# A change to a kernel

A Trainium2 kernel in raw Bass. Each change is traced through the code before it is run; then its result is given, and at the end why.

## The inputs

From the reference program:

~~~python
D_MODEL = 2048
BATCH = 1
SEQ = 256
DEPTH = 1
N_ATTN_HEADS = 8
HEAD_DIM = 128
D_ATTN = N_ATTN_HEADS * HEAD_DIM
D_CONV = D_MODEL - D_ATTN
D_MIX = D_ATTN + D_CONV
D_IN = 3 * D_ATTN + 2 * D_CONV
DILATED_BRANCHES = ((128, 1), (512, 4), (2048, 16))
BLK = 128
CONV_WIDTH = 31
D_FF = ((-(-8 * D_MODEL // 3) + 255) // 256) * 256
D_PLE = 256
EPS = 1e-6
kernel_name = "hymba_dilated_attn_conformer_conv_hybrid"
_drawn_inputs = setup_inputs
def setup_inputs(seed: int = 0) -> dict:
    key = jax.random.key(seed)
    ks = jax.random.split(key, 20)
    def nrm(k, shape, scale):
        return jax.random.normal(k, shape, jnp.float32) * scale
    def gain(k, n):
        return 1.0 + 0.02 * jax.random.normal(k, (DEPTH, n), jnp.float32)
    return {
        "x": nrm(ks[0], (BATCH, SEQ, D_MODEL), 1.0),
        "p": nrm(ks[1], (DEPTH, BATCH, SEQ, D_PLE), 1.0),
        "g_mix": gain(ks[2], D_MODEL),
        "w_in": nrm(ks[3], (DEPTH, D_MODEL, D_IN), D_MODEL ** -0.5),
        "w_dw": nrm(ks[4], (DEPTH, CONV_WIDTH, 1, D_CONV), CONV_WIDTH ** -0.5),
        "b_dw": nrm(ks[5], (DEPTH, D_CONV), 0.02),
        "g_conv_ln": gain(ks[6], D_CONV),
        "b_conv_ln": nrm(ks[7], (DEPTH, D_CONV), 0.02),
        "w_out": nrm(ks[8], (DEPTH, D_MIX, D_MODEL), D_MIX ** -0.5),
        "g_ffn": gain(ks[9], D_MODEL),
        "w_gate": nrm(ks[10], (DEPTH, D_MODEL, D_FF), D_MODEL ** -0.5),
        "w_up": nrm(ks[11], (DEPTH, D_MODEL, D_FF), D_MODEL ** -0.5),
        "w_down": nrm(ks[12], (DEPTH, D_FF, D_MODEL), D_FF ** -0.5),
        "g_ple": gain(ks[13], D_MODEL),
        "w_pgate": nrm(ks[14], (DEPTH, D_MODEL, D_MODEL), D_MODEL ** -0.5),
        "b_pgate": nrm(ks[15], (DEPTH, D_MODEL), 0.02),
        "w_ple": nrm(ks[16], (DEPTH, D_PLE, D_MODEL), D_PLE ** -0.5),
        "g_final": 1.0 + 0.02 * jax.random.normal(ks[17], (D_MODEL,), jnp.float32),
    }
def setup_inputs(seed=0):
    import zlib
    import numpy as np
    out = dict(_drawn_inputs(seed))
    spreads = {}
    factors = {'g_mix': 5.547,
     'b_dw': 10.19,
     'g_conv_ln': 18.975,
     'b_conv_ln': 19.963,
     'g_ffn': 4.358,
     'g_ple': 64.0,
     'b_pgate': 64.0,
     'g_final': 8.0}
    for name, (base, spread) in spreads.items():
        noise = np.random.default_rng([zlib.crc32(name.encode()), seed]).standard_normal(out[name].shape)
        drawn = base * np.exp(spread * noise) if base else spread * noise
        out[name] = __import__('jax').numpy.asarray(drawn.astype(out[name].dtype))
    for name, factor in factors.items():
        out[name] = (out[name] * factor).astype(out[name].dtype)
    return out
~~~

## The kernel

This version passes the check below. Parts that the changes do not touch are left out, as marked.

~~~python
import concourse.bass as bass
from concourse import mybir
from contextlib import ExitStack
F32 = mybir.dt.float32
F32R = mybir.dt.float32r
I32 = mybir.dt.int32
ALU = mybir.AluOpType
ACT = mybir.ActivationFunctionType
AX = mybir.AxisListType
P = 128
T = 256
TT = T // P
D = 2048
KC = D // P
NP = 512
HEADS, DH = 8, 128
D_ATTN = HEADS * DH
D_CONV = D - D_ATTN
CC = D_CONV // P
TAPS = 31
PAD = TAPS - 1
D_FF = 5632
FP = D_FF // NP
D_PLE = 256
EPS = 1e-6
SCALE = float(DH) ** -0.5
NEG = -1e30
# ... lines 28 to 33 stand in the diff
FFN0 = WO_C + 16
LOOP0 = FFN0 + 16
LOOPS = FP - 1
PER_LOOP = 24
PLE0 = LOOP0 + PER_LOOP * LOOPS
# ... lines 39 to 41 left out
WARM_UPS = (6, 1, 3)
RAW = 4
SLOTS = 4
AHEAD = SLOTS
LAST = END - 8
LAST_PIECES = [(0, slice(0, NP)), (1, slice(0, NP // 2)), (1, slice(NP // 2, NP))]
# ... lines 48 to 58 left out
CONV_STEPS = [(18, 48), (48, 84)]
CONV_OPS = 4 * (TAPS - 1)
MEAN_AT, VAR_AT, SPREAD_AT = 85, 88, 89
G_MIX, G_FFN, G_PLE, B_DW, G_LN, B_LN, N_PAR = 0, 16, 32, 48, 56, 64, 72
def by_pool(m):
    return m < POOL_UNTIL and (m % 4 == 3 or m % 2 == 1 and m >= POOL_HALF)
def lo_count(m, it=0):
    return sum(by_pool(i) == by_pool(m) for i in range(m + 1)) + PER_LOOP * it
def taps_done(g, m):
    first, end = CONV_STEPS[g]
# ... lines 69 to 75 left out
def hybrid_decoder_layer(nc, x, p, g_mix, w_in, w_dw, b_dw, g_conv_ln, b_conv_ln, w_out, g_ffn,
                         w_gate, w_up, w_down, g_ple, w_pgate, b_pgate, w_ple, g_final, out):
    x_rows = x[0].rearrange("(t p) d -> p t d", p=P)
# ... lines 79 to 82 left out
    w_in_v, w_out_v, w_gate_v, w_up_v = by_rows(w_in), by_rows(w_out), by_rows(w_gate), by_rows(w_up)
    w_down_v, w_pgate_v, w_ple_v = by_rows(w_down), by_rows(w_pgate), by_rows(w_ple)
    with ExitStack() as ctx:
        def sb(name, shape, dt=F32):
            return ctx.enter_context(nc.sbuf_tensor(name, shape, dt))
        def sem(name):
            return ctx.enter_context(nc.semaphore(name))
        w_raw = sb("w_raw", [P, RAW, 4, NP])
        w_hi = sb("w_hi", [P, SLOTS, 2, NP], F32R)
        w_lo = sb("w_lo", [P, SLOTS, 2, NP], F32R)
        nT_hi = sb("nT_hi", [P, KC, T], F32R)
        nT_lo = sb("nT_lo", [P, KC, T], F32R)
        oT_hi = sb("oT_hi", [P, KC, T], F32R)
        oT_lo = sb("oT_lo", [P, KC, T], F32R)
        pleT_hi = sb("pleT_hi", [P, 2, T], F32R)
        pleT_lo = sb("pleT_lo", [P, 2, T], F32R)
        h = sb("h", [P, TT, D])
        ident = sb("ident", [P, P])
        mean_w = sb("mean_w", [P, P])
        par = sb("par", [P, N_PAR])
        taps = sb("taps", [P, CC, 32])
        rb = sb("rb", [P, T])
        count = sb("count", [P, 384])
# ... lines 106 to 137 left out
        p_raw = part(6384, TT, D_PLE)
        taps_raw = part(6896, D_CONV)
        par_raw = part(7920, P)
# ... lines 141 to 143 left out
        pw = part(2048, TT, D)
        b_rows = part(6144, D)
        gf_rows = part(8192, D)
        ps = [ctx.enter_context(nc.psum_tensor(f"ps{i}", [P, NP], F32)) for i in range(8)]
        LOW = [(ps[0], ps[1]), (ps[2], ps[3])]
        HIGH = [(ps[4], ps[5]), (ps[6], ps[7])]
        PLE_BANKS = [LOW[0], LOW[1], HIGH[1], LOW[0]]
        SCORES_BANK, LN_BANK = ps[4], ps[5]
        def values_bank(hd):
            return SCORES_BANK if hd in (5, 7) else ps[7]
        def conv_sum(c):
            if c < 6:
                bank = ps[4] if c < 2 else ps[5]
                return bank[:, (c % 2) * T:(c % 2 + 1) * T]
# ... lines 158 to 163 stand in the diff
        def slot_of(m):
            if LAST <= m < LAST + 4:
                return spare_hi[:, m - LAST], spare_lo[:, m - LAST]
            return w_hi[:, m % SLOTS], w_lo[:, m % SLOTS]
        def slot_free(engine, m, it=0):
            if LAST <= m < LAST + 4:
                engine.wait_ge(half_done, PG0)
            elif m >= LAST + 4:
                engine.wait_ge(half_done, m - 2 * SLOTS + 1)
# ... lines 173 to 179 stand in the diff
        hi_ready, lo_ready, lo_ready_pool = sem("hi_ready"), sem("lo_ready"), sem("lo_ready_pool")
        half_done = sem("half_done")
        panel_read = sem("panel_read")
        consts_ready, ident_ready, pad_ready, dist_ready = sem("consts_ready"), sem("ident_ready"), sem("pad_ready"), sem("dist_ready")
        par_turned, par_ready = sem("par_turned"), sem("par_ready")
        small_turned, taps_ready, pleT_hi_ready, pleT_ready = sem("small_turned"), sem("taps_ready"), sem("pleT_hi_ready"), sem("pleT_ready")
        mask_step = sem("mask_step")
        hT_done, nT_hi_ready, nT_ready = sem("hT_done"), sem("nT_hi_ready"), sem("nT_ready")
        sq_ready, sum_ready, msq_ready, rstd_ready = sem("sq_ready"), sem("sum_ready"), sem("msq_ready"), sem("rstd_ready")
        rb_spread, rb_ready, q_scale_ready = sem("rb_spread"), sem("rb_ready"), sem("q_scale_ready")
        gate_c_ready, u_ready = sem("gate_c_ready"), sem("u_ready")
        conv_step, tap0_ready, conv_added = sem("conv_step"), sem("tap0_ready"), sem("conv_added")
        mean_ready, centered, dev_squared, dev_added, var_ready = sem("mean_ready"), sem("centered"), sem("dev_squared"), sem("dev_added"), sem("var_ready")
        ln_spread, ln_scaled, ln_silu, convT_hi_ready, convT_ready = sem("ln_spread"), sem("ln_scaled"), sem("ln_silu"), sem("convT_hi_ready"), sem("convT_ready")
        scores_ready, masked_ready, ntop_ready, exp_ready = sem("scores_ready"), sem("masked_ready"), sem("ntop_ready"), sem("exp_ready")
        den_ready, rden_ready, prob_ready = sem("den_ready"), sem("rden_ready"), sem("prob_ready")
        probT_turned, probT_ready, o_done, oT_hi_ready, oT_ready = sem("probT_turned"), sem("probT_ready"), sem("o_done"), sem("oT_hi_ready"), sem("oT_ready")
        h_ready = sem("h_ready")
        table_loaded = sem("table_loaded")
        swish_ready, act_ready, actT_turned, actT_hi_ready, actT_ready = sem("swish_ready"), sem("act_ready"), sem("actT_turned"), sem("actT_hi_ready"), sem("actT_ready")
        pw_ready, gate_in, gate_p_ready, gated = sem("pw_ready"), sem("gate_in"), sem("gate_p_ready"), sem("gated")
        hg_ready, hg_last_ready, y_left_ready, y_right_ready, last_done = sem("hg_ready"), sem("hg_last_ready"), sem("y_left_ready"), sem("y_right_ready"), sem("last_done")
# ... lines 202 to 208 stand in the diff
                        sp.wait_ge(lo_ready, lo_count(last - 1))
# ... lines 210 to 231 stand in the diff
                        sp.dma_start(taps_raw[0:TAPS, :], w_dw[0, :, 0, :]).then_inc(small_loaded, 16)
                        sp.dma_start(p_raw[:, :, :], p_rows).then_inc(small_loaded, 16)
                    load(n, w_in_v[:, 4 * k:4 * k + 4, column:column + NP])
                    n += 1
            for blocks in ((0,), (1,), (2, 3)):
                for c in range(4):
                    for k in blocks:
                        load(n, w_out_v[:, 4 * k:4 * k + 4, c * NP:(c + 1) * NP])
                        n += 1
            for w in (w_gate_v, w_up_v):
                for k in range(4):
                    load(n, w[:, 4 * k:4 * k + 4, 0:NP])
                    n += 1
            sp.wait_ge(convT_ready, 2)
            sp.wait_ge(oT_ready, HEADS)
            sp.dma_start(b_rows, b_pgate[0].partition_broadcast(P)).then_inc(rows_loaded, 16)
            sp.dma_start(gf_rows, g_final.partition_broadcast(P)).then_inc(rows_loaded, 16)
# ... lines 249 to 255 left out
            for c in range(2):
                load(n, w_ple_v[:, :, 2 * c * NP:2 * (c + 1) * NP],
                     dst=w_raw[:, n % RAW].rearrange("p (k f) n -> p k (f n)", f=2))
# ... lines 259 to 266 left out
            for i, (t, right, cols) in enumerate(OUT_PIECES):
                sp.wait_ge(y_right_ready if right else y_left_ready, i // 2 + 1)
                sp.dma_start(out_rows[:, t, cols], h[:, t, cols]).then_inc(out_stored[i], 16)
            for stored in out_stored:
                sp.wait_ge(stored, 16)
        @block.gpsimd
        def _(pool):
            nc.gpsimd.memset(ident[:, :], 0.0).then_inc(ident_ready, 1)
# ... lines 275 to 277 left out
            nc.gpsimd.affine_select(out=ident[:, :], in_=ident[:, :], compare_op=ALU.not_equal, fill=1.0,
# ... lines 279 to 282 left out
            def root(norm, order, tiles=slice(0, TT)):
# ... lines 284 to 286 left out
                nc.gpsimd.tensor_tensor(rstd[:, norm, tiles], msq[:, norm, tiles], power[:, tiles], ALU.pow).then_inc(rstd_ready, 1)
            def split_lo(m):
                pool.wait_ge(hi_ready, m + 1)
                slot_free(pool, m)
                rows = slice(2 * (m % 2), 2 * (m % 2) + 2)
# ... lines 292 to 298 stand in the diff
                    nc.gpsimd.tensor_tensor(group_sum[:, :, :], conv[:, 0:2], conv[:, 2:4], ALU.add).then_inc(conv_added, 1)
                    pool.wait_ge(conv_added, 1)
                    nc.gpsimd.tensor_tensor(group_sum[:, 0], group_sum[:, 0], group_sum[:, 1], ALU.add).then_inc(conv_added, 1)
                if m == AHEAD + MEAN_AT - 2:
                    pool.wait_ge(conv_step, 2 * CONV_OPS)
# ... lines 304 to 306 left out
                if m == AHEAD + MEAN_AT + 2:
                    root(4, 1)
                if m == AHEAD + MEAN_AT:
# ... lines 310 to 319 left out
            for c in range(3):
                pool.wait_ge(sq_ready, 8 * 3 + 2 * (c + 1))
                for t in range(TT):
                    cols = slice(c * NP, (c + 1) * NP)
                    nc.gpsimd.tensor_tensor(h[:, t, cols], h[:, t, cols], gf_rows[:, cols], ALU.mult).then_inc(hg_ready, 1)
            for t in range(TT):
                root(3, 4 + t, slice(t, t + 1))
# ... lines 327 to 336 stand in the diff
            squares = [0]
            def sum_squares(norm, c):
                for t in range(TT):
                    square(norm, t, c, slice(c * NP, (c + 1) * NP))
            def square(norm, t, at, cols):
                if squares[0]:
                    sc.wait_ge(sq_ready, squares[0])
# ... lines 344 to 356 stand in the diff
                    sc.wait_ge(probT_turned, hd - 1)
                for lo, hi, t in ((0, P, 0), (P, 384, 1)):
                    ins = nc.scalar.activation(prob[:, hd % 2, lo:hi], masked[:, hd % 2, lo:hi], ACT.Exp,
                                               scale=q_scale[:, t:t + 1], bias=ntop[:, hd, t:t + 1])
                ins.then_inc(exp_ready, 1)
            def divide(hd):
                sc.wait_ge(rden_ready, hd + 1)
                for lo, hi, t in ((0, P, 0), (P, 384, 1)):
                    ins = nc.scalar.activation(prob[:, hd % 2, lo:hi], prob[:, hd % 2, lo:hi], ACT.Copy,
                                               scale=rden[:, hd, t:t + 1])
                ins.then_inc(prob_ready, 1)
            sc.dma_start(par_raw[0:KC, :], g_mix[0].rearrange("(r c) -> r c", c=P)).then_inc(par_loaded, 16)
# ... lines 369 to 380 stand in the diff
                if IN_PANELS[q] == "q1":
                    sc.wait_ge(scores_ready, 4)
                for b in range(2):
                    bank = pair_of(q)[b]
                    if kind == "v":
                        ins = nc.scalar.activation(v_sb[:, b, g * NP:(g + 1) * NP], bank[:, :], ACT.Copy, scale=rstd[:, 0, b:b + 1])
                    else:
# ... lines 388 to 401 stand in the diff
                for g in range(2):
                    if m == CONV_STEPS[g][0]:
                        sc.wait_ge(u_ready, g + 1)
                        sc.wait_ge(pad_ready, 1)
# ... lines 406 to 411 stand in the diff
                        ins.then_inc(tap0_ready, 1)
                    if m == 16 * (g + 1):
                        sc.wait_ge(panel_read, 2 * g + 2)
                        nc.scalar.activation(gate_c[:, :, :], gate_c[:, :, :], ACT.Sigmoid).then_inc(gate_c_ready, 1)
                for hd in range(HEADS):
# ... lines 417 to 420 left out
                    if m == TURN_AT[hd] + 1:
# ... lines 422 to 424 left out
                        nc.scalar.activation(probT[:, hd % 4], ps[6][:, 0:384], ACT.Copy).then_inc(probT_ready, 1)
                    if m == VALUES_AT[hd] + 1:
                        sc.wait_ge(o_done, hd + 1)
                        nc.scalar.activation(oT_hi[:, hd], values_bank(hd)[:, 0:T], ACT.Copy).then_inc(oT_hi_ready, 1)
# ... lines 429 to 438 left out
                if m in (SPREAD_AT + 1, SPREAD_AT + 2):
                    first = 4 * (m - SPREAD_AT - 1)
                    for c in range(first, first + 4):
                        if c % 2 == 0:
                            sc.wait_ge(ln_scaled, c // 2 + 1)
                        nc.scalar.activation(conv[:, c], conv[:, c], ACT.Silu, scale=par[:, G_LN + c:G_LN + c + 1],
                                             bias=par[:, B_LN + c:B_LN + c + 1]).then_inc(ln_silu, 1)
                if m == SPREAD_AT + 3:
                    for i in range(2):
                        sc.wait_ge(ln_silu, 4 * i + 4)
                        nc.scalar.activation(oT_hi[:, HEADS + 4 * i:HEADS + 4 * i + 4], conv[:, 4 * i:4 * i + 4],
                                             ACT.Copy).then_inc(convT_hi_ready, 1)
# ... lines 451 to 484 left out
            for m in range(PLE0, END):
                if m == PLE0 + 1:
                    act_hi(LOOPS)
                for c in {PLE0 + 1: (0,), PLE0 + 2: (1,), PLE0 + 4: (2, 3)}.get(m, ()):
                    sc.wait_ge(half_done, PLE0 + (2 if c < 2 else 4))
# ... lines 490 to 506 left out
            for i, (t, cols) in enumerate(LAST_PIECES):
# ... lines 508 to 510 left out
                square(3, t, 3 + cols.start * 2 // NP, slice(3 * NP + cols.start, 3 * NP + cols.stop))
                if cols.stop == NP:
                    sc.wait_ge(rstd_ready, 5 + t)
                    for tile, right, out_cols in OUT_PIECES:
                        if tile == t and right:
                            sc.wait_ge(hg_ready, 6)
                            sc.wait_ge(hg_last_ready, i + 1)
                            nc.scalar.activation(h[:, t, out_cols], h[:, t, out_cols], ACT.Identity,
                                                 scale=rstd[:, 3, t:t + 1]).then_inc(y_right_ready, 1)
        @block.vector
        def _(ve):
            def split_lo(m, it=0):
                ve.wait_ge(hi_ready, m + 1 + PER_LOOP * it)
                slot_free(ve, m, it)
# ... lines 525 to 539 stand in the diff
                ve.wait_ge(sum_ready, norm + 1)
                nc.vector.tensor_scalar(msq[:, norm], msq[:, norm], 1.0 / D, EPS, ALU.mult, ALU.add).then_inc(msq_ready, 1)
            def along_tokens(n):
                return rb[:, :].unsqueeze(1).broadcast_to([P, n, T])
            def add_panel(q, c, done, it=0):
                ve.wait_ge(half_done, done + PER_LOOP * it)
                for t in range(TT):
                    cols = slice(c * NP, (c + 1) * NP)
                    ins = nc.vector.tensor_tensor(h[:, t, cols], pair_of(q)[t][:, :], h[:, t, cols], ALU.add)
                ins.then_inc(panel_read, 1)
            def conv_ops(m):
                for g, (first, end) in enumerate(CONV_STEPS):
                    if first <= m < end:
                        for i in range(taps_done(g, m), taps_done(g, m + 1)):
# ... lines 554 to 558 left out
                            dst = conv[:, c] if tap == TAPS - 1 else conv_sum(c)
# ... lines 560 to 562 left out
            def mask_steps(m):
# ... lines 564 to 573 left out
                if m == 7:
                    ve.wait_ge(mask_step, 5)
                    nc.vector.scalar_tensor_tensor(count[:, :], dist, 0.0, branches, ALU.is_ge, ALU.mult).then_inc(mask_step, 1)
                    ve.wait_ge(mask_step, 6)
                    nc.vector.tensor_scalar(mask[:, :], count[:, :], 0.0, NEG, ALU.is_equal, ALU.mult).then_inc(mask_step, 1)
            def row_max(hd):
# ... lines 580 to 585 left out
                for lo, hi, t in ((0, P, 0), (P, 384, 1)):
                    ins = nc.vector.tensor_tensor_reduce(
                        out=masked[:, hd % 2, lo:hi], in0=SCORES_BANK[:, lo:hi], in1=mask[:, lo:hi],
                        scale=1.0, scalar=3 * NEG, op0=ALU.add, op1=ALU.max, accum_out=top[:, hd, t:t + 1])
                ins.then_inc(masked_ready, 1)
                ve.wait_ge(masked_ready, hd + 1)
                nc.vector.scalar_tensor_tensor(ntop[:, hd], top[:, hd], -1.0, q_scale[:, :], ALU.mult, ALU.mult).then_inc(ntop_ready, 1)
            def normalise(hd):
                ve.wait_ge(exp_ready, hd + 1)
                for lo, hi, t in ((0, P, 0), (P, 384, 1)):
                    ins = nc.vector.tensor_tensor_reduce(
                        out=prob[:, hd % 2, lo:hi], in0=prob[:, hd % 2, lo:hi], in1=count[:, lo:hi],
                        scale=1.0, scalar=0.0, op0=ALU.mult, op1=ALU.add, accum_out=den[:, hd, t:t + 1])
                ins.then_inc(den_ready, 1)
                ve.wait_ge(den_ready, hd + 1)
                nc.vector.reciprocal(rden[:, hd], den[:, hd]).then_inc(rden_ready, 1)
# ... lines 602 to 608 stand in the diff
                    ve.wait_ge(scores_ready, 4)
                if name == "cg1":
                    ve.wait_ge(u_ready, 1)
                for b in range(2):
                    dst = {"k": kT[:, 2 * b:2 * b + 2], "cg": gate_c[:, 2 * b:2 * b + 2],
                           "cv": u[:, 4 * g + 2 * b:4 * g + 2 * b + 2, PAD:PAD + T]}[kind]
                    ins = nc.vector.tensor_tensor(dst, pair_of(q)[b][:, :].rearrange("p (c t) -> p c t", c=2), along_tokens(2), ALU.mult)
                ins.then_inc(panel_read, 1)
# ... lines 617 to 648 stand in the diff
                for g in range(2):
                    if m == 16 * (g + 1) + 1:
                        ve.wait_ge(gate_c_ready, g + 1)
                        ve.wait_ge(panel_read, 2 * g + 2)
                        nc.vector.tensor_tensor(u[:, 4 * g:4 * g + 4, PAD:PAD + T], u[:, 4 * g:4 * g + 4, PAD:PAD + T],
                                                gate_c[:, :, :], ALU.mult).then_inc(u_ready, 1)
                for hd in range(HEADS):
# ... lines 656 to 659 left out
                    if m == VALUES_AT[hd] + (2 if hd < HEADS - 1 else 1):
                        ve.wait_ge(oT_hi_ready, hd + 1)
                        nc.vector.tensor_tensor(oT_lo[:, hd], values_bank(hd)[:, 0:T], oT_hi[:, hd].bitcast(F32), ALU.subtract).then_inc(oT_ready, 1)
# ... lines 663 to 675 left out
            def ln_steps(m):
                def wide(tokens):
                    return tokens.unsqueeze(1).broadcast_to([P, 2, T])
                if m == MEAN_AT:
                    ve.wait_ge(mean_ready, 1)
                    for i in range(4):
                        c = slice(2 * i, 2 * i + 2)
                        nc.vector.tensor_tensor(conv[:, c], conv[:, c], wide(LN_BANK[:, 0:T]), ALU.subtract).then_inc(centered, 1)
                if m == VAR_AT:
                    ve.wait_ge(var_ready, 1)
                    nc.vector.tensor_scalar(msq[:, 4], LN_BANK[:, 0:TT], EPS, None, ALU.add).then_inc(msq_ready, 1)
# ... lines 687 to 767 left out
            def last_gated(i):
# ... lines 769 to 771 left out
                nc.vector.tensor_tensor(gate_p[:, t, cols], gate_p[:, t, cols], pw[:, t, h_cols], ALU.mult).then_inc(gated, 1)
                ve.wait_ge(gated, 6 + i + 1)
                nc.vector.tensor_tensor(h[:, t, h_cols], h[:, t, h_cols], gate_p[:, t, cols], ALU.add).then_inc(h_ready, 1)
            def last_gain(i):
# ... lines 776 to 778 left out
                nc.vector.tensor_tensor(h[:, t, h_cols], h[:, t, h_cols], gf_rows[:, h_cols], ALU.mult).then_inc(hg_last_ready, 1)
            ve.wait_ge(h_ready, 3)
            for i, (t, cols) in enumerate(LAST_PIECES):
# ... lines 782 to 791 left out
                nc.vector.tensor_scalar(msq[:, 3, t:t + 1], msq[:, 3, t:t + 1], 1.0 / D, EPS, ALU.mult, ALU.add).then_inc(msq_ready, 1)
# ... lines 793 to 795 left out
                for tile, right, out_cols in OUT_PIECES:
                    if tile == t and not right:
                        nc.vector.tensor_scalar(h[:, t, out_cols], h[:, t, out_cols], rstd[:, 3, t:t + 1], None, ALU.mult).then_inc(y_left_ready, 1)
        @block.tensor
        def _(pe):
            def arrived(m, it=0):
                pe.wait_ge(lo_ready_pool if by_pool(m) else lo_ready, lo_count(m, it))
            def tokens_by_columns(m, banks, x_hi, x_lo, first, last, it=0):
                arrived(m, it)
                s = m % SLOTS
                for k in range(2):
                    for t in range(TT):
                        rows = slice(t * P, (t + 1) * P)
                        start, stop = first and k == 0, last and k == 1
                        nc.tensor.matmul(banks[t][:, :], x_hi[:, k, rows], w_hi[:, s, k], start=start, stop=False)
# ... lines 811 to 816 stand in the diff
                for k in range(2):
                    for c in range(4):
                        dst = banks[c // 2][:, (c % 2) * T:(c % 2 + 1) * T]
                        cols = slice(c * P, (c + 1) * P)
                        start, stop = first and k == 0 and c % 2 == 0, last and k == 1
                        nc.tensor.matmul(dst, w_hi[:, s, k, cols], x_hi[:, k], start=start, stop=False, skip_group_check=True)
                        nc.tensor.matmul(dst, w_hi[:, s, k, cols], x_lo[:, k], start=False, stop=False, skip_group_check=True)
                        ins = nc.tensor.matmul(dst, w_lo[:, s, k, cols], x_hi[:, k], start=False, stop=stop, skip_group_check=True)
                ins.then_inc(half_done, 1)
            def turn(src, c, banks, chunks=range(4)):
                for k in chunks:
                    for t in range(TT):
                        at = (k % 2) * T + t * P
                        ins = nc.tensor.transpose(banks[k // 2][:, at:at + P], src[:, t, c * NP + k * P:c * NP + (k + 1) * P], ident[:, :])
                return ins
            def turn_h(norm, c, banks):
                turn(h, c, banks).then_inc(hT_done, 1)
# ... lines 834 to 850 left out
            def values(hd):
# ... lines 852 to 859 left out
                cols = slice(hd * DH, (hd + 1) * DH)
# ... lines 861 to 863 left out
            def spread(norm, bank, at):
                for t in range(TT):
                    ins = nc.tensor.matmul(bank[:, at + t * P:at + (t + 1) * P], rstd[:, norm, t:t + 1].broadcast_to([P, P]),
                                           ident[:, :], start=True, stop=True)
                return ins
            def before(m):
# ... lines 870 to 908 stand in the diff
                    if m == TURN_AT[hd]:
                        turn_probs(hd)
                    if m == VALUES_AT[hd]:
                        values(hd)
                if m == MEAN_AT:
# ... lines 914 to 918 left out
                if m == VAR_AT:
                    pe.wait_ge(dev_added, 3)
                    for t in range(TT):
# ... lines 922 to 934 left out
                for c in range(4):
                    if m == WO_C + 4 * (c + 1) + 2:
                        pe.wait_ge(panel_read, Q_WO_C + c + 1)
                        pe.wait_ge(nT_ready, 4 + c)
                        turn_h(1, c, HIGH[0])
                    if m == FFN0 + 2 * c:
                        pe.wait_ge(nT_ready, 4 + c + 1)
            def turn_last(c):
                pe.wait_ge(panel_read, Q_DOWN_LAST + c + 1)
                if c:
                    pe.wait_ge(nT_ready, 8 + c)
                else:
                    pe.wait_ge(pw_ready, 4)
                turn_h(2, c, LOW[0])
            def turn_act(j):
                pe.wait_ge(act_ready, j + 1)
                pe.wait_ge(panel_read, Q_DOWN - 1 + 4 * j)
                turn(act, 0, HIGH[0]).then_inc(actT_turned, 1)
            def warm_up(times):
                for _ in range(times):
                    nc.tensor.matmul(ps[7][:, 0:P], mean_w[:, :], mean_w[:, :], start=True, stop=True)
            pe.wait_ge(consts_ready, 1)
            warm_up(WARM_UPS[0])
            pe.wait_ge(ident_ready, 2)
            pe.wait_ge(par_loaded, 16)
# ... lines 960 to 967 stand in the diff
                product(m, pair_of(q), nT_hi[:, rows], nT_lo[:, rows], k == 0, k == 7)
            for q0, start, halves, k0 in ((Q_WO_A, WO_A, 2, 0), (Q_WO_B, WO_B, 2, 4), (Q_WO_C, WO_C, 4, HEADS)):
                for c in range(4):
                    for k in range(halves):
                        m = start + halves * c + k
# ... lines 973 to 975 left out
                        rows = slice(k0 + 2 * k, k0 + 2 * k + 2)
                        tokens_by_columns(m, pair_of(q0 + c), oT_hi[:, rows], oT_lo[:, rows], k == 0, k == halves - 1)
            for m in range(FFN0, LOOP0):
# ... lines 979 to 982 left out
                rows = slice(2 * k, 2 * k + 2)
                tokens_by_columns(m, LOW[(m - FFN0) // 8], nT_hi[:, rows], nT_lo[:, rows], k == 0, k == 7)
            with pe.Fori(0, LOOPS) as it:
                pe.wait_ge(swish_ready, it + 1)
                for k in range(8):
                    if k == 2:
                        turn_act(it)
                    rows = slice(2 * k, 2 * k + 2)
                    tokens_by_columns(LOOP0 + k, LOW[0], nT_hi[:, rows], nT_lo[:, rows], k == 0, k == 7, it)
                pe.wait_ge(act_ready, it + 1)
                for k in range(8):
                    rows = slice(2 * k, 2 * k + 2)
                    tokens_by_columns(LOOP0 + 8 + k, LOW[1], nT_hi[:, rows], nT_lo[:, rows], k == 0, k == 7, it)
                pe.wait_ge(actT_ready, it + 1)
                for c in range(4):
                    pe.wait_ge(panel_read, Q_DOWN + c - 1 + 4 * it)
                    for k in range(2):
                        rows = slice(2 * k, 2 * k + 2)
                        tokens_by_columns(LOOP0 + 16 + 2 * c + k, pair_of(Q_DOWN + c), oT_hi[:, rows], oT_lo[:, rows], k == 0, k == 1, it)
            for c in range(2):
# ... lines 1003 to 1007 left out
                for k in range(2):
                    m = PLE0 + 2 * c + k
                    arrived(m)
                    for f in range(2):
                        if c == 1 and k == 0 and f == 1:
                            pe.wait_ge(pw_ready, 1)
                        for t in range(TT):
                            rows = slice(t * P, (t + 1) * P)
                            dst = PLE_BANKS[2 * c + f][t][:, :]
# ... lines 1017 to 1021 left out
            for c in range(4):
# ... lines 1023 to 1025 left out
                for k in range(2):
                    if k == 0 and c >= 2:
                        turn_last(c - 2)
                    rows = slice(2 * k, 2 * k + 2)
                    tokens_by_columns(DOWN0 + 2 * c + k, pair_of(Q_DOWN_LAST + c), oT_hi[:, rows], oT_lo[:, rows], k == 0, k == 1)
            for c in range(3):
# ... lines 1032 to 1035 left out
                for k in range(8):
# ... lines 1037 to 1040 left out
                    rows = slice(2 * k, 2 * k + 2)
                    tokens_by_columns(PG0 + 8 * c + k, pair_of(Q_PG + c), nT_hi[:, rows], nT_lo[:, rows], k == 0, k == 7)
            pe.wait_ge(gate_in, 4)
            for i, (t, cols) in enumerate(LAST_PIECES):
                for m in range(LAST, END):
# ... lines 1046 to 1048 left out
                    for k in range(2):
                        row = 2 * (m - LAST) + k
                        dst, tok = last_banks[i][:, cols], slice(t * P, (t + 1) * P)
# ... lines 1052 to 1071 left out
~~~

## The check

Each version is built for the chip and then run in the instruction-level simulator with its race detector on. The run must end, and the outputs must be finite and agree with the reference within bounds. A version can fail by a data race, a semaphore race, a deadlock, NaN or inf, wrong values, a read of memory that it has not written, or a refusal by the build. The simulator fills memory that was never written with NaN and refuses most reads of bytes that still belong to an earlier tile.

## Change 1, to the kernel above

~~~diff
--- before.py
+++ after.py
@@ -28,6 +28,10 @@
 IN0 = 0
 IN_PANELS = ["cv0", "cg0", "cv1", "cg1", "q0", "k0", "v0", "q1", "k1", "v1"]
 IN_COLUMN = {"q": 0, "k": D_ATTN, "v": 2 * D_ATTN, "cv": 3 * D_ATTN, "cg": 3 * D_ATTN + D_CONV}
+PAIRED = 16
+VALUE_COLUMN, GATE_COLUMN = IN_COLUMN["cv"], IN_COLUMN["cg"]
+X_TURN_AT = {1: 2, 2: 5, 3: 9}
+SMALL_AT, RB_AT = 10, 15
 WO_A = IN0 + 8 * len(IN_PANELS)
 WO_B = WO_A + 8
 WO_C = WO_B + 8
@@ -158,6 +162,8 @@
             return conv[:, c]
         last_banks = [HIGH[1][0], HIGH[1][1], LOW[1][0]]
         def pair_of(q):
+            if q == 2:
+                return HIGH[1]
             return LOW[q % 2] if q < Q_DOWN else HIGH[q % 2]
         spare_hi = oT_hi[:, :, :].rearrange("p (s k a) t -> p s k (a t)", k=2, a=2)
         spare_lo = oT_lo[:, :, :].rearrange("p (s k a) t -> p s k (a t)", k=2, a=2)
@@ -173,7 +179,11 @@
             elif m >= SLOTS:
                 engine.wait_ge(half_done, m - SLOTS + 1 + PER_LOOP * it)
         raw_ready = [sem(f"raw_ready{i}") for i in range(RAW)]
-        raw_first, x_first, hT_first, nT_hi_first, nT_first = sem("raw_first"), sem("x_first"), sem("hT_first"), sem("nT_hi_first"), sem("nT_first")
+        raw_first = [sem(f"raw_first{i}") for i in range(4)]
+        raw_value = [sem(f"raw_value{i}") for i in range(RAW)]
+        raw_gate = [sem(f"raw_gate{i}") for i in range(RAW)]
+        x_first, hT_first, nT_hi_first, nT_first = sem("x_first"), sem("hT_first"), sem("nT_hi_first"), sem("nT_first")
+        hi_first, lo_first = sem("hi_first"), sem("lo_first")
         x_loaded = [sem(f"x_loaded{i}") for i in range(4)]
         par_loaded, small_loaded, rows_loaded = sem("par_loaded"), sem("small_loaded"), sem("rows_loaded")
         out_stored = [sem(f"out_stored{i}") for i in range(len(OUT_PIECES))]
@@ -202,7 +212,7 @@
         block = ctx.enter_context(nc.Block())
         @block.sync
         def _(sp):
-            def load(n, src, it=0, dst=None):
+            def slot_split(n, it=0):
                 if n >= RAW:
                     last = 2 * (n - RAW) + 1
                     if by_pool(last):
@@ -210,22 +220,33 @@
                         sp.wait_ge(lo_ready_pool, lo_count(last))
                     else:
                         sp.wait_ge(lo_ready, lo_count(last, it))
+            def load(n, src, it=0, dst=None):
+                slot_split(n, it)
                 sp.dma_start(w_raw[:, n % RAW] if dst is None else dst, src).then_inc(raw_ready[n % RAW], 16)
-            n = 0
-            for panel in IN_PANELS:
+            def load_x(at, count, x_sem):
+                sp.dma_start(h[:, :, at:at + count], x_rows[:, :, at:at + count]).then_inc(x_sem, 16)
+            def load_value(n):
+                slot_split(n)
+                sp.dma_start(w_raw[:, n % RAW, 0:2], w_in_v[:, 2 * n:2 * n + 2, VALUE_COLUMN:VALUE_COLUMN + NP]).then_inc(raw_value[n % RAW], 16)
+            def load_gate(n):
+                sp.dma_start(w_raw[:, n % RAW, 2:4], w_in_v[:, 2 * n:2 * n + 2, GATE_COLUMN:GATE_COLUMN + NP]).then_inc(raw_gate[n % RAW], 16)
+            load_x(0, NP // 2, x_first)
+            for i, column in enumerate((VALUE_COLUMN, VALUE_COLUMN, GATE_COLUMN, GATE_COLUMN)):
+                sp.dma_start(w_raw[:, 0, i], w_in_v[:, i % 2, column:column + NP]).then_inc(raw_first[i], 16)
+            load_x(NP // 2, NP // 2, x_loaded[0])
+            load_value(1)
+            load_x(NP, NP, x_loaded[1])
+            load_gate(1)
+            for n in range(2, PAIRED // 2):
+                load_value(n)
+                load_gate(n)
+                if n in (2, 4):
+                    load_x((n // 2 + 1) * NP, NP, x_loaded[n // 2 + 1])
+            n = PAIRED // 2
+            for panel in IN_PANELS[2:]:
                 column = IN_COLUMN[panel[:-1]] + NP * int(panel[-1])
                 for k in range(4):
-                    if n == 0:
-                        for rows, cols, x_sem, w_sem in ((slice(0, 2), slice(0, NP // 2), x_first, raw_first),
-                                                         (slice(2, 4), slice(NP // 2, NP), x_loaded[0], raw_ready[0])):
-                            sp.dma_start(h[:, :, cols], x_rows[:, :, cols]).then_inc(x_sem, 16)
-                            sp.dma_start(w_raw[:, 0, rows], w_in_v[:, rows, column:column + NP]).then_inc(w_sem, 16)
-                        n += 1
-                        continue
-                    if n < 4:
-                        cols = slice(n * NP, (n + 1) * NP)
-                        sp.dma_start(h[:, :, cols], x_rows[:, :, cols]).then_inc(x_loaded[n], 16)
-                    if n == 4:
+                    if n == PAIRED // 2:
                         for at, v, rows in ((G_FFN, g_ffn, KC), (G_PLE, g_ple, KC), (B_DW, b_dw, CC),
                                             (G_LN, g_conv_ln, CC), (B_LN, b_conv_ln, CC)):
                             sp.dma_start(par_raw[at:at + rows, :], v[0].rearrange("(r c) -> r c", c=P)).then_inc(small_loaded, 16)
@@ -292,7 +313,7 @@
                 nc.gpsimd.tensor_tensor(w_lo[:, m % SLOTS], w_raw[:, (m // 2) % RAW, rows],
                                         w_hi[:, m % SLOTS].bitcast(F32), ALU.subtract).then_inc(lo_ready_pool, 1)
             for m in filter(by_pool, range(POOL_UNTIL)):
-                if m == AHEAD + 7:
+                if m == AHEAD + 15:
                     root(0, 0)
                 if m == AHEAD + 51:
                     pool.wait_ge(conv_step, CONV_OPS)
@@ -327,10 +348,10 @@
         @block.scalar
         def _(sc):
             def split_hi(m, it=0):
-                if m == 0:
-                    sc.wait_ge(raw_first, 16)
+                if m < PAIRED:
+                    sc.wait_ge((raw_gate if m % 2 else raw_value)[(m // 2) % RAW], 16 * (m // 2 // RAW + 1) - (16 if m // 2 % RAW == 0 else 0))
                 else:
-                    sc.wait_ge(raw_ready[(m // 2) % RAW], 16 * (m // 2 // RAW + 1) + 48 * it)
+                    sc.wait_ge(raw_ready[(m // 2) % RAW], 16 * (m // 2 // RAW + 1 - PAIRED // 2 // RAW) + 48 * it)
                 slot_free(sc, m, it)
                 rows = slice(2 * (m % 2), 2 * (m % 2) + 2)
                 nc.scalar.activation(slot_of(m)[0], w_raw[:, (m // 2) % RAW, rows], ACT.Copy).then_inc(hi_ready, 1)
@@ -344,13 +365,20 @@
                 nc.scalar.activation(junk[:, 0:cols.stop - cols.start], h[:, t, cols], ACT.Square,
                                      accum_out=sq[:, norm, t, at:at + 1]).then_inc(sq_ready, 1)
                 squares[0] += 1
+            def split_hi_first(m, k):
+                sc.wait_ge(raw_first[2 * m + k], 16)
+                ins = nc.scalar.activation(w_hi[:, m, k], w_raw[:, 0, 2 * m + k], ACT.Copy)
+                ins.then_inc(hi_ready if k else hi_first, 1)
+            def gain_hi_first(k):
+                sc.wait_ge(hT_first, k + 1)
+                nc.scalar.activation(nT_hi[:, k], HIGH[k][0][:, 0:T], ACT.Identity,
+                                     scale=par[:, G_MIX + k:G_MIX + k + 1]).then_inc(nT_hi_first, 1)
             def gain_hi(norm, g_at, c, banks, chunks=range(4)):
-                first = chunks == range(2)
-                sc.wait_ge(hT_first if first else hT_done, 4 * norm + c + 1)
+                sc.wait_ge(hT_done, 4 * norm + c + 1)
                 for k in chunks:
                     ins = nc.scalar.activation(nT_hi[:, 4 * c + k], banks[k // 2][:, (k % 2) * T:(k % 2 + 1) * T],
                                                ACT.Identity, scale=par[:, g_at + 4 * c + k:g_at + 4 * c + k + 1])
-                ins.then_inc(nT_hi_first if first else nT_hi_ready, 1)
+                ins.then_inc(nT_hi_ready, 1)
             def exps(hd):
                 sc.wait_ge(ntop_ready, hd + 1)
                 if hd >= 2:
@@ -369,12 +397,14 @@
             sc.wait_ge(consts_ready, 2)
             nc.scalar.activation(warm[:, :], power[:, :], ACT.Copy).then_inc(table_loaded, 1)
             sc.wait_ge(par_ready, 1)
-            for m in range(AHEAD):
-                if m < 2:
-                    gain_hi(0, G_MIX, 0, HIGH[0], range(2 * m, 2 * m + 2))
+            for k in range(2):
+                gain_hi_first(k)
+                split_hi_first(0, k)
+            for k in range(2):
+                split_hi_first(1, k)
+            gain_hi(0, G_MIX, 0, HIGH[0], range(2, 4))
+            for m in range(2, AHEAD):
                 split_hi(m)
-                if m == 2:
-                    gain_hi(0, G_MIX, 1, HIGH[1])
             def take_panel(q):
                 kind, g = IN_PANELS[q][0], int(IN_PANELS[q][-1])
                 sc.wait_ge(half_done, 8 * (q + 1))
@@ -388,14 +418,16 @@
                         ins = nc.scalar.activation(qT[:, 2 * b:2 * b + 2], bank[:, :].rearrange("p (c t) -> p c t", c=2), ACT.Copy)
                 ins.then_inc(panel_read, 1)
             def step(m):
-                for c in range(2, 4):
-                    if m == 2 * c - 2:
+                for c in range(1, 4):
+                    if m == X_TURN_AT[c]:
                         gain_hi(0, G_MIX, c, HIGH[c % 2])
-                if m in (1, 3, 5, 6):
-                    sum_squares(0, m // 2)
-                if m == 6:
+                    if m == X_TURN_AT[c] + 2:
+                        sum_squares(0, c)
+                if m == 1:
+                    sum_squares(0, 0)
+                if m == SMALL_AT:
                     sc.wait_ge(small_turned, 1)
-                    nc.scalar.activation(pleT_hi[:, :, :], ps[3][:, :].rearrange("p (k t) -> p k t", k=2),
+                    nc.scalar.activation(pleT_hi[:, :, :], ps[5][:, :].rearrange("p (k t) -> p k t", k=2),
                                          ACT.Copy).then_inc(pleT_hi_ready, 1)
                 if 8 < m <= WO_A and m % 8 == 0 and IN_PANELS[m // 8 - 1] in ("q0", "q1", "v1"):
                     take_panel(m // 8 - 1)
@@ -406,6 +438,8 @@
                         sc.wait_ge(taps_ready, 1)
                         if g:
                             sc.wait_ge(conv_step, CONV_OPS)
+                        else:
+                            sc.wait_ge(pleT_ready, 1)
                         for c in range(4 * g, 4 * g + 4):
                             ins = nc.scalar.activation(conv_sum(c), u[:, c, 0:T], ACT.Identity, scale=taps[:, c, 0:1],
                                                        bias=par[:, B_DW + c:B_DW + c + 1])
@@ -525,15 +559,25 @@
                 rows = slice(2 * (m % 2), 2 * (m % 2) + 2)
                 hi, lo = slot_of(m)
                 nc.vector.tensor_tensor(lo, w_raw[:, (m // 2) % RAW, rows], hi.bitcast(F32), ALU.subtract).then_inc(lo_ready, 1)
+            def split_lo_first(m, k):
+                if k:
+                    ve.wait_ge(hi_ready, m + 1)
+                else:
+                    ve.wait_ge(hi_first, m + 1)
+                nc.vector.tensor_tensor(w_lo[:, m, k], w_raw[:, 0, 2 * m + k], w_hi[:, m, k].bitcast(F32),
+                                        ALU.subtract).then_inc(lo_ready if k else lo_first, 1)
+            def gain_lo_first(k):
+                ve.wait_ge(nT_hi_first, k + 1)
+                nc.vector.scalar_tensor_tensor(nT_lo[:, k], HIGH[k][0][:, 0:T], par[:, G_MIX + k:G_MIX + k + 1],
+                                               nT_hi[:, k].bitcast(F32), ALU.mult, ALU.subtract).then_inc(nT_first, 1)
             def gain_lo(norm, g_at, c, banks, chunks=range(4)):
-                first = chunks == range(2)
-                ve.wait_ge(nT_hi_first if first else nT_hi_ready, 4 * norm + c + 1)
+                ve.wait_ge(nT_hi_ready, 4 * norm + c + 1)
                 for k in chunks:
                     ins = nc.vector.scalar_tensor_tensor(
                         nT_lo[:, 4 * c + k], banks[k // 2][:, (k % 2) * T:(k % 2 + 1) * T],
                         par[:, g_at + 4 * c + k:g_at + 4 * c + k + 1], nT_hi[:, 4 * c + k].bitcast(F32),
                         ALU.mult, ALU.subtract)
-                ins.then_inc(nT_first if first else nT_ready, 1)
+                ins.then_inc(nT_ready, 1)
             def mean_square(norm, order):
                 ve.wait_ge(sq_ready, 8 * (norm + 1))
                 nc.vector.reduce_sum(msq[:, norm], sq[:, norm, :, 0:4], axis=AX.X).then_inc(sum_ready, 1)
@@ -602,7 +646,7 @@
             def take_panel(q):
                 name = IN_PANELS[q]
                 kind, g = name[:-1], int(name[-1])
-                ve.wait_ge(half_done, 8 * (q + 1))
+                ve.wait_ge(half_done, PAIRED - 1 if q == 0 else 8 * (q + 1))
                 if q == 0:
                     ve.wait_ge(rb_ready, 1)
                 if name == "k1":
@@ -617,32 +661,34 @@
             ve.wait_ge(par_turned, 1)
             nc.vector.tensor_copy(par[:, 0:KC], ps[3][:, 0:KC]).then_inc(par_ready, 1)
             ve.wait_ge(par_ready, 1)
-            for m in range(AHEAD):
-                if m < 2:
-                    gain_lo(0, G_MIX, 0, HIGH[0], range(2 * m, 2 * m + 2))
+            for k in range(2):
+                gain_lo_first(k)
+                split_lo_first(0, k)
+            for k in range(2):
+                split_lo_first(1, k)
+            gain_lo(0, G_MIX, 0, HIGH[0], range(2, 4))
+            for m in range(2, AHEAD):
                 if not by_pool(m):
                     split_lo(m)
-                if m == 2:
-                    gain_lo(0, G_MIX, 1, HIGH[1])
             def step(m):
-                for c in range(2, 4):
-                    if m == 2 * c - 2:
+                for c in range(1, 4):
+                    if m == X_TURN_AT[c]:
                         gain_lo(0, G_MIX, c, HIGH[c % 2])
-                if m == 6:
+                if m == SMALL_AT:
                     ve.wait_ge(small_turned, 1)
-                    nc.vector.tensor_copy(taps[:, :, 0:TAPS], ps[2][:, 0:CC * 32].rearrange("p (c k) -> p c k", k=32)[:, :, 0:TAPS])
-                    nc.vector.tensor_copy(par[:, KC:N_PAR], ps[2][:, T + KC:T + N_PAR]).then_inc(taps_ready, 1)
+                    nc.vector.tensor_copy(taps[:, :, 0:TAPS], ps[4][:, 0:CC * 32].rearrange("p (c k) -> p c k", k=32)[:, :, 0:TAPS])
+                    nc.vector.tensor_copy(par[:, KC:N_PAR], ps[4][:, T + KC:T + N_PAR]).then_inc(taps_ready, 1)
                     ve.wait_ge(pleT_hi_ready, 1)
-                    nc.vector.tensor_tensor(pleT_lo[:, :, :], ps[3][:, :].rearrange("p (k t) -> p k t", k=2),
+                    nc.vector.tensor_tensor(pleT_lo[:, :, :], ps[5][:, :].rearrange("p (k t) -> p k t", k=2),
                                             pleT_hi[:, :, :].bitcast(F32), ALU.subtract).then_inc(pleT_ready, 1)
-                if m == 7:
+                if m == X_TURN_AT[3] + 3:
                     mean_square(0, 0)
                 mask_steps(m)
-                if m == 9:
+                if m == RB_AT:
                     ve.wait_ge(rb_spread, 1)
                     nc.vector.tensor_scalar(q_scale[:, :], rstd[:, 0], SCALE, None, ALU.mult).then_inc(q_scale_ready, 1)
                     nc.vector.tensor_copy(rb[:, :], ps[6][:, 0:T]).then_inc(rb_ready, 1)
-                if m == 10:
+                if m == PAIRED:
                     take_panel(0)
                 if 8 < m <= WO_A and m % 8 == 0 and IN_PANELS[m // 8 - 1][0] in "ck":
                     take_panel(m // 8 - 1)
@@ -811,6 +857,21 @@
                         nc.tensor.matmul(banks[t][:, :], x_hi[:, k, rows], w_lo[:, s, k], start=False, stop=False)
                         ins = nc.tensor.matmul(banks[t][:, :], x_lo[:, k, rows], w_hi[:, s, k], start=False, stop=stop)
                 ins.then_inc(half_done, 1)
+            def first_column(m, k):
+                def column(w_part, x_part, opens):
+                    for c in range(4):
+                        ins = nc.tensor.matmul(LOW[m][c // 2][:, (c % 2) * T:(c % 2 + 1) * T], w_part[:, m, k, c * P:(c + 1) * P], x_part[:, k],
+                                               start=opens and k == 0 and c % 2 == 0, stop=False, skip_group_check=True)
+                    return ins
+                pe.wait_ge(hi_ready if k else hi_first, m + 1)
+                pe.wait_ge(nT_hi_first, k + 1)
+                column(w_hi, nT_hi, True)
+                pe.wait_ge(nT_first, k + 1)
+                column(w_hi, nT_lo, False)
+                pe.wait_ge(lo_ready if k else lo_first, m + 1)
+                ins = column(w_lo, nT_hi, False)
+                if k:
+                    ins.then_inc(half_done, 1)
             def columns_by_tokens(m, banks, x_hi, x_lo, first, last):
                 arrived(m)
                 s = m % SLOTS
@@ -870,39 +931,39 @@
                 if m == 0:
                     warm_up(WARM_UPS[1])
                     pe.wait_ge(x_first, 16)
-                    turn(h, 0, HIGH[0], range(2)).then_inc(hT_first, 1)
+                    for k in range(2):
+                        for t in range(TT):
+                            ins = nc.tensor.transpose(HIGH[k][0][:, t * P:(t + 1) * P], h[:, t, k * P:(k + 1) * P], ident[:, :])
+                        ins.then_inc(hT_first, 1)
+                    warm_up(WARM_UPS[2])
+                if m == 1:
+                    pe.wait_ge(par_ready, 1)
                     pe.wait_ge(x_loaded[0], 16)
                     turn(h, 0, HIGH[0], range(2, 4)).then_inc(hT_done, 1)
-                    warm_up(WARM_UPS[2])
-                    pe.wait_ge(nT_first, 1)
-                if m == 1:
-                    pe.wait_ge(nT_ready, 1)
-                for c in {1: (1,), 2: (2,), 4: (3,)}.get(m, ()):
-                    pe.wait_ge(x_loaded[c], 16)
-                    if c >= 2:
-                        pe.wait_ge(nT_ready, c - 1)
-                    turn_h(0, c, HIGH[c % 2])
-                if m == 6:
+                for c in range(1, 4):
+                    if m == X_TURN_AT[c]:
+                        pe.wait_ge(x_loaded[c], 16)
+                        if c >= 2:
+                            pe.wait_ge(nT_ready, c - 1)
+                        turn_h(0, c, HIGH[c % 2])
+                if m == SMALL_AT:
                     pe.wait_ge(small_loaded, 16 * 7)
-                    pe.wait_ge(par_ready, 1)
+                    pe.wait_ge(nT_ready, 3)
                     for c in range(CC):
-                        nc.tensor.transpose(ps[2][:, c * 32:c * 32 + TAPS], taps_raw[0:TAPS, c * P:(c + 1) * P], ident[0:TAPS, 0:TAPS])
-                    nc.tensor.transpose(ps[2][:, T:T + N_PAR], par_raw[0:N_PAR, :], ident[0:N_PAR, 0:N_PAR])
+                        nc.tensor.transpose(ps[4][:, c * 32:c * 32 + TAPS], taps_raw[0:TAPS, c * P:(c + 1) * P], ident[0:TAPS, 0:TAPS])
+                    nc.tensor.transpose(ps[4][:, T:T + N_PAR], par_raw[0:N_PAR, :], ident[0:N_PAR, 0:N_PAR])
                     for k in range(2):
                         for t in range(TT):
                             at = k * T + t * P
-                            ins = nc.tensor.transpose(ps[3][:, at:at + P], p_raw[:, t, k * P:(k + 1) * P], ident[:, :])
+                            ins = nc.tensor.transpose(ps[5][:, at:at + P], p_raw[:, t, k * P:(k + 1) * P], ident[:, :])
                     ins.then_inc(small_turned, 1)
-                if 2 <= m < 8 and m % 2 == 0:
-                    pe.wait_ge(nT_ready, m // 2 + 1)
-                if m == 9:
+                if 2 <= m < PAIRED and m % 2 == 0:
+                    pe.wait_ge(nT_ready, m // 4 + 1)
+                if m == RB_AT:
                     pe.wait_ge(rstd_ready, 1)
                     spread(0, ps[6], 0).then_inc(rb_spread, 1)
-                if m == 10:
+                if m == PAIRED:
                     pe.wait_ge(rb_ready, 1)
-                if m == 8:
-                    pe.wait_ge(taps_ready, 1)
-                    pe.wait_ge(pleT_ready, 1)
                 for hd in range(HEADS):
                     if m == SCORES_AT[hd]:
                         scores(hd)
@@ -960,8 +1021,12 @@
             nc.tensor.transpose(ps[3][:, 0:KC], par_raw[0:KC, :], ident[0:KC, 0:KC]).then_inc(par_turned, 1)
             for m in range(IN0, WO_A):
                 before(m)
-                q, k = m // 8, m % 8
-                if k == 0 and q >= 2:
+                if m < 2:
+                    for k in range(2):
+                        first_column(m, k)
+                    continue
+                q, k = (m // 8, m % 8) if m >= PAIRED else (m % 2, m // 2)
+                if k == 0 and q >= 3:
                     pe.wait_ge(panel_read, q - 1)
                 product = tokens_by_columns if IN_PANELS[q][0] == "v" else columns_by_tokens
                 rows = slice(2 * k, 2 * k + 2)
~~~

### Trace

1. The hunks in order.
   - Constants: `PAIRED`, `X_TURN_AT`, `SMALL_AT`, `RB_AT`.
   - `pair_of(2)` becomes HIGH[1], that is ps[6] and ps[7].
   - Semaphores: four `raw_first`, four each of `raw_value` and `raw_gate`, plus `hi_first` and `lo_first`.
   - SP: loads 0 to 7 pair value rows with gate rows in each `w_raw` slot.
   - Pool: `root(0, 0)` moves to m = 19.
   - Scalar: new `split_hi` thresholds and split first steps; x gains, squares and the small read move; ps[3] becomes ps[5]; tap 0 gains a `pleT_ready` wait.
   - Vector: `split_lo_first` and `gain_lo_first`; small reads from ps[4] and ps[5]; `take_panel(0)` at 16.
   - PE: `first_column`, new `before`, and interleaved q, k for m < 16.

2. Does each split read its own DMA? Load 0 places value rows 0, 1 in sub-slots 0, 1 and gate rows 0, 1 in sub-slots 2, 3. `split_hi_first(m, k)` waits `raw_first[2 * m + k]` and reads sub-slot 2m+k. For m = 2, 3 the semaphore is index 1, threshold 16. For m = 8 it is index 0, 16*2-16 = 16, and load 4 is its first increment. For m = 10, index 1 gives 32 after loads 1 and 5. For m = 16, `raw_ready[0]` gives 16*(2+1-2) = 16, met by load 8, its first user. In the loop twelve loads over four slots still add 48. The numbers agree.

3. Can a load overwrite a slot still being read? `load_value(4)` gives last = 1 and waits lo_ready 2. Both k=1 low splits increment `lo_ready`, and the Vector queue is strict FIFO. Those low splits follow the high splits through `hi_first` and `hi_ready`. `load_value(5)` has last = 3, a pool block, so SP waits both vector and pool counts. `load_gate(n)` has no wait but follows `load_value(n)` on SP, whose wait covered all four rows. Load 5 cannot increment `raw_value[1]` before load 1 was consumed, so the Trainium skill's warning on DMA pages about two in-flight DMAs sharing a semaphore is met.

4. First products. PE transposes chunk 0 to ps[4] and chunk 1 to ps[6], raising `hT_first` to 1 and 2. Scalar reads HIGH[k][0], then Vector reads it after `nT_hi_first`. `first_column(0, 0)` waits hi_first 1, nT_hi_first 1, nT_first 1, lo_first 1; with k = 1 it waits hi_ready 1, nT counts 2, lo_ready 1. For m = 1 the counts are 2 each. Every increment comes earlier in the Scalar and Vector programs, ahead of their waits on chunks 2 and 3. Each m adds one `half_done` increment.

5. Are the accumulation bits right? In `first_column`, start is set only for the high product, k = 0, c = 0 and 2. The PSUM page of the Trainium skill says a first matmul clears the whole bank's bits, so c = 1 and 3 then overwrite, and later products add. LOW[0] and LOW[1] alternate afterwards, but those are different banks. The small transposes, which would clear bits, have moved out of ps[2] and ps[3].

6. Does m = 1 trample ps[3], which held the turned parameters? `before(1)` waits `par_ready`, incremented by the copy out of ps[3].

7. HIGH banks. At m = 1, chunks 2 and 3 go to ps[5], unused before. At m = 2, block 1 goes to ps[6], ps[7]; PE already waited nT_first 2, so both readers of ps[6] are done. Block 2 at m = 5 waits nT_ready 1; block 3 at m = 9 waits nT_ready 2. The small turn at m = 10 waits nT_ready 3, so ps[4], ps[5] are free. The spread to ps[6] at m = 15 follows nT_ready 4, taken at m = 12. Warm-ups write ps[7] on PE before block 1. No two engines meet on a bank.

8. Rows against `nT_ready`: m = 2 has k = 1, rows 2:4, block 0, wait 1. m = 4 has rows 4:6, wait 2. m = 8 waits 3, m = 12 waits 4, m = 14 waits 4. Odd m follow on the same queue.

9. Panel reads. Panel 0 ends at m = 14, half_done 15 = PAIRED-1. Panel 1 ends at m = 15, half_done 16. Vector at step 16 takes both in order and raises `panel_read` to 2. Panel 2 starts at m = 16 in HIGH[1] after `rb_ready`, so the spread has been read. Panel 3 reuses LOW[1] after panel_read 2; panel 4 uses LOW[0] after 3. Panel 2 is read at step 24, and PE has waited panel_read 4 by panel 5, before attention uses ps[6] or ps[7].

10. Do the small values leave ps[4], ps[5] before the convolution uses them? Tap 0 at step 18 waits `taps_ready` and the added `pleT_ready`; Vector produced both at step 10. Panel 2 is outside these banks. The removed PE waits at m = 8 guarded ps[2] and ps[3], which the small turn no longer touches.

11. Possible cycle around the norm. Squares fall at Scalar steps 1, 4, 7, 11, giving eight. Vector reduces at step 12. Pool meets `root(0, 0)` before block 19 (19 % 4 = 3, so it is a pool block); block 15 before it needs half_done 12. PE stops for rstd at m = 15 with 15 halves done, so Pool is not held by PE. The spread, `rb_ready` and panel 0 follow. With either order of step and split in the unprinted loops, Vector has no block 19 to split. SP issues small loads after load 7, whose wait is pool block 7, half_done 4, well before PE m = 10. The chain closes.

12. Aliases of `p_raw`, `taps_raw` and `junk` are left out. The latest readers of `p_raw` and `taps_raw` now finish by m = 11, and the first panel write moves from step 10 to step 16, after PE's m = 15 spread. Printed lines leave no new overlap. Thirteen more semaphores on roughly a hundred stay below the 256 on the core, of which some are reserved.

13. The riskiest new access is panel 2 writing ps[6], ps[7] at m = 16 without a panel_read wait. It closes through `nT_ready` 4 at m = 12 and `pe.wait_ge(rb_ready, 1)` at `m == PAIRED`. No fault follows from the steps, so the forecast is that the kernel ends with correct values, some residual risk lying in the unprinted lines.

Verdict before the run: it passes the check (chance of passing: 86 in 100).

### Result

The version passed the check.

## Why change 1 passed

A near version failed with a data race:

~~~text
PsumBankConflict: PSUM bank conflict (core 0): DVE READ(ps4) and the earlier Activation READ(ps4) both use PSUM bank 4, partitions 0-31, and nothing orders them: the earlier instruction is Activation instruction #5 and engine DVE is only synchronized with Activation instructions through #3.
Prior Instruction I-568 : ACT Activation wait:S[hT_first]>=1 out=[dt.float32r@nT_hi_set+256:[[4096, 128], [1, 256]]] in=[dt.float32@ps4_set+256:[[512, 128], [1, 256]], 0, dt.float32@par_set+1:[[72, 128], [1, 1]], 0] func=ActivationFunctionType.Identity  update:S[nT_hi_first]++1
[cut]
~~~

From that version to this one:

~~~diff
--- before.py
+++ after.py
@@ -371,6 +371,6 @@
                 ins.then_inc(hi_ready if k else hi_first, 1)
             def gain_hi_first(k):
-                sc.wait_ge(hT_first, 1)
-                nc.scalar.activation(nT_hi[:, k], HIGH[0][0][:, k * T:(k + 1) * T], ACT.Identity,
+                sc.wait_ge(hT_first, k + 1)
+                nc.scalar.activation(nT_hi[:, k], HIGH[k][0][:, 0:T], ACT.Identity,
                                      scale=par[:, G_MIX + k:G_MIX + k + 1]).then_inc(nT_hi_first, 1)
             def gain_hi(norm, g_at, c, banks, chunks=range(4)):
@@ -569,5 +569,5 @@
             def gain_lo_first(k):
                 ve.wait_ge(nT_hi_first, k + 1)
-                nc.vector.scalar_tensor_tensor(nT_lo[:, k], HIGH[0][0][:, k * T:(k + 1) * T], par[:, G_MIX + k:G_MIX + k + 1],
+                nc.vector.scalar_tensor_tensor(nT_lo[:, k], HIGH[k][0][:, 0:T], par[:, G_MIX + k:G_MIX + k + 1],
                                                nT_hi[:, k].bitcast(F32), ALU.mult, ALU.subtract).then_inc(nT_first, 1)
             def gain_lo(norm, g_at, c, banks, chunks=range(4)):
@@ -932,5 +932,8 @@
                     warm_up(WARM_UPS[1])
                     pe.wait_ge(x_first, 16)
-                    turn(h, 0, HIGH[0], range(2)).then_inc(hT_first, 1)
+                    for k in range(2):
+                        for t in range(TT):
+                            ins = nc.tensor.transpose(HIGH[k][0][:, t * P:(t + 1) * P], h[:, t, k * P:(k + 1) * P], ident[:, :])
+                        ins.then_inc(hT_first, 1)
                     warm_up(WARM_UPS[2])
                 if m == 1:
~~~

The easiest place to break is chunk 1 of the first transposes. `gain_hi_first(1)` needs only `hT_first`, so Scalar can read it while Vector is still in `gain_lo_first(0)`. Here `HIGH[k][0][:, 0:T]` puts chunk 0 in ps[4] and chunk 1 in ps[6]. Within one k, `ve.wait_ge(nT_hi_first, k + 1)` orders Vector's read after Scalar's.

The near version read `HIGH[0][0][:, k * T:(k + 1) * T]`, so both chunks shared ps[4]. I-568 has input `ps4_set+256`, output `nT_hi_set+256` and scale `par_set+1`, which makes it `gain_hi_first(1)`, Activation #5. The DVE instruction is cut from the message. It is likely `gain_lo_first(0)`, whose `nT_hi_first` wait reaches only Activation #3. Nothing orders it against #5.

The deciding rule is in both the message and the PSUM page of the Trainium skill: two engines on one bank and quadrant need an order, even when both only read and the columns are disjoint. The page measured Scalar and Vector reads colliding on trn2, with wrong data. The near version on a chip: not run.

Later uses are ordered too. `first_column(0, 1)` waits `nT_first` 2 before block 1 overwrites ps[6] at m = 2, and chunks 2 and 3 use ps[5].

The trace in hindsight. The forecast was right. Step 4 carries the deciding facts, "chunk 0 to ps[4] and chunk 1 to ps[6]", and step 7 concludes "No two engines meet on a bank". Neither sets Scalar's k = 1 read against Vector's k = 0 read, the pair that the split banks protect, and step 13 names panel 2 as riskiest instead.

The recount agrees: thresholds 16, 32 and 16 in step 2, `half_done` 15 and 16 in step 9, reduction at step 12, thirteen added semaphores. One clause of step 4 is false: "For m = 1 the counts are 2 each" holds for the `hi` and `lo` semaphores, but with k = 0 `first_column(1, 0)` waits `nT_hi_first` 1 and `nT_first` 1. The conclusion stands, since PE has already waited for 2 of each at m = 0.

Step 3 takes `by_pool(1)` as false in the wait of `load_value(4)` although `POOL_HALF` is left out. Step 12 rests on left-out aliases, and steps 9 to 11 partly on unprinted attention times and loops. The pass settles those doubts for the simulator only.

To carry over. When one PSUM evacuation is cut into chunks that Scalar and Vector read in turn, compare Scalar's next chunk with Vector's current one: without an order between them, they need different banks (or quadrants), not just different columns.
